# A change to a kernel

A Trainium2 kernel in Tile for eight cores. Each change is traced through the code before it is run; then its result is given, and at the end why.

## The inputs

From the reference program:

~~~python
D_MODEL = 1024
BATCH = 1
SEQ = 2048
DEPTH = 1
CHUNK = 64
N_MIXERS = 4
HEAD_DIM = 64
N_HEADS = D_MODEL // HEAD_DIM
MIX_WIDTH = N_HEADS * HEAD_DIM
A_KV_HEADS = 2
A_WINDOW = 128
A_WINDOW_CHUNKS = A_WINDOW // CHUNK
B_QBLOCK = 128
C_KERNEL = 31
C_CHANNELS = MIX_WIDTH
D_PREV_CHUNKS = 8
D_BAND = D_PREV_CHUNKS + 1
D_MAX_REL = 128
D_REL_SIZE = (CHUNK - 1) + D_MAX_REL + 1
N_MEM = 256
MEM_HEADS = 4
MEM_WIDTH = MEM_HEADS * HEAD_DIM
BRANCH_WIDTH = MIX_WIDTH + MEM_WIDTH
EPS = 1e-6
NEG = -1e30
A_IN = N_HEADS * HEAD_DIM + 2 * A_KV_HEADS * HEAD_DIM
B_IN = 3 * MIX_WIDTH + N_HEADS
C_IN = 2 * C_CHANNELS
D_IN = 3 * MIX_WIDTH
MIXER_IN = (A_IN, B_IN, C_IN, D_IN)
kernel_name = 'hybrid_streaming_encoder_block'
_drawn_inputs = setup_float32
def setup_float32(seed: int = 0) -> dict:
    key = jax.random.key(0)
    ks = jax.random.split(key, 26)
    f32 = jnp.float32
    def nrm(k, shape, scale):
        return jax.random.normal(k, shape, f32) * scale
    def gain(k, shape):
        return 1.0 + 0.1 * jax.random.normal(k, shape, f32)
    nA, nB, nC, nD = (len(range(m, DEPTH, N_MIXERS)) for m in range(N_MIXERS))
    def cols(m):
        return MIXER_IN[m] + MEM_WIDTH + BRANCH_WIDTH
    return {
        'x': nrm(ks[0], (BATCH, SEQ, D_MODEL), 1.0),
        'mem': nrm(ks[1], (BATCH, N_MEM, D_MODEL), 1.0),
        'norm_g': gain(ks[2], (DEPTH, D_MODEL)),
        'mem_q_norm_g': gain(ks[3], (DEPTH, HEAD_DIM)),
        'w_out': nrm(ks[4], (DEPTH, BRANCH_WIDTH, D_MODEL), BRANCH_WIDTH ** -0.5),
        'a_w_in': nrm(ks[5], (nA, D_MODEL, cols(0)), D_MODEL ** -0.5),
        'a_q_norm_g': gain(ks[6], (nA, HEAD_DIM)),
        'a_k_norm_g': gain(ks[7], (nA, HEAD_DIM)),
        'a_sink': nrm(ks[8], (nA, N_HEADS), 0.5),
        'b_w_in': nrm(ks[9], (nB, D_MODEL, cols(1)), D_MODEL ** -0.5),
        'b_f_bias': 1.0 + 0.5 * jax.random.normal(ks[10], (nB, N_HEADS), f32),
        'b_q_norm_g': gain(ks[11], (nB, HEAD_DIM)),
        'b_k_norm_g': gain(ks[12], (nB, HEAD_DIM)),
        'c_w_in': nrm(ks[13], (nC, D_MODEL, cols(2)), D_MODEL ** -0.5),
        'c_pw_bias': nrm(ks[14], (nC, 2 * C_CHANNELS), 0.02),
        'c_dw_w': nrm(ks[15], (nC, C_KERNEL, C_CHANNELS), C_KERNEL ** -0.5),
        'c_dw_bias': nrm(ks[16], (nC, C_CHANNELS), 0.02),
        'c_ln_g': gain(ks[17], (nC, C_CHANNELS)),
        'c_ln_b': nrm(ks[18], (nC, C_CHANNELS), 0.02),
        'd_w_in': nrm(ks[19], (nD, D_MODEL, cols(3)), D_MODEL ** -0.5),
        'd_q_norm_g': gain(ks[20], (nD, HEAD_DIM)),
        'd_k_norm_g': gain(ks[21], (nD, HEAD_DIM)),
        'd_rel_bias': nrm(ks[22], (nD, N_HEADS, D_REL_SIZE), 0.5),
        'mem_norm_g': gain(ks[23], (D_MODEL,)),
        'mem_w_kv': nrm(ks[24], (D_MODEL, 2 * MEM_WIDTH), D_MODEL ** -0.5),
        'mem_k_norm_g': gain(ks[25], (HEAD_DIM,)),
    }
def setup_float32(seed=0):
    import zlib
    import numpy as np
    out = dict(_drawn_inputs(seed))
    spreads = {}
    factors = {'mem_q_norm_g': 8.0,
     'a_q_norm_g': 4.417,
     'a_k_norm_g': 4.775,
     'a_sink': 64.0,
     'mem_norm_g': 8.0,
     'mem_k_norm_g': 8.0}
    for name, (base, spread) in spreads.items():
        noise = np.random.default_rng([zlib.crc32(name.encode()), seed]).standard_normal(out[name].shape)
        drawn = base * np.exp(spread * noise) if base else spread * noise
        out[name] = __import__('jax').numpy.asarray(drawn.astype(out[name].dtype))
    for name, factor in factors.items():
        out[name] = (out[name] * factor).astype(out[name].dtype)
    return out
def setup_inputs():
    return {k: jnp.asarray(v).astype(jnp.bfloat16) for k, v in setup_float32(0).items()}
~~~

## The kernel

This version passes the check below. Lines that stand in the diff are not repeated here, as marked.

~~~python
import ml_dtypes
import numpy as np
import concourse.bass as bass
from concourse import mybir
from concourse.libnrt import (
    PhysicalAddress,
    get_dma_mask_from_physical,
    logical_to_physical_core_id,
)
F32 = mybir.dt.float32
BF = mybir.dt.bfloat16
HF = mybir.dt.float16
AF = mybir.ActivationFunctionType
OP = mybir.AluOpType
# ... lines 15 to 20 stand in the diff
    bf = ml_dtypes.bfloat16
    ident = np.eye(128, dtype=np.float32).astype(bf)
    slopes = 2.0 ** (-8.0 * np.arange(1, 17, dtype=np.float64) / 16)
    diag = np.zeros((64, 16, 64), np.float32)
    for h in range(16):
        diag[np.arange(64), h, np.arange(64)] = -slopes[h]
    q = np.arange(64)[:, None]
    j = np.arange(64)[None, :]
    prev, own = (q + 64 - j).astype(np.float32), np.abs(q - j).astype(np.float32)
    dist = np.zeros((8, 64, 2, 4, 128), np.float32)
    for n in range(4):
        lo, hi = (own, prev) if n % 2 == 0 else (prev, own)
        dist[:, :, :, n, :64] = lo[None, :, None, :]
        dist[:, :, :, n, 64:] = hi[None, :, None, :]
    dist[0, :, :, 0, 64:] = 1e30
    return (
        ident,
        diag.reshape(64, 1024).astype(bf),
        dist.reshape(512, 1024).astype(bf),
    )
def kernel(tc, ins, outs):
    nc = tc.nc
    ident_np, diag_np, dist_np = _tables()
    ident_d = nc.inline_tensor(ident_np, name="ident_t")
    diag_d = nc.inline_tensor(diag_np, name="diag_t")
    dist_d = nc.inline_tensor(dist_np, name="dist_t")
    x2 = ins["x"][0]
    w_in = ins["a_w_in"][0].rearrange("(kb p) c -> p kb c", p=128)
    w_out = ins["w_out"][0].rearrange("(kb p) c -> p kb c", p=128)
    mem2 = ins["mem"][0]
    w_mem = ins["mem_w_kv"].rearrange("(kb p) c -> p kb c", p=128)
    out2 = outs[0][0]
    pid = nc.sync.partition_id()
# ... lines 54 to 94 stand in the diff
        mem_sb = cst.tile([128, 2, 1024], BF, name="mem_sb")
        qTd = cst.tile([128, 4, 16, 64], BF, name="qTd")
        kTd = cst.tile([128, 2, 4, 128], BF, name="kTd")
# ... lines 98 to 189 stand in the diff
            rr = sml.tile([128, 8], F32, name="hrr", tag="hrr")
            nc.scalar.activation(sq[r0:r1, 0 : heads * 64], ps[r0:r1, 0 : heads * 64], AF.Square)
            nc.vector.tensor_reduce(
                ss[r0:r1, 0:heads],
                sq[r0:r1, 0 : heads * 64].rearrange("p (h d) -> p h d", d=64),
                AX.X,
                OP.add,
            )
            nc.vector.tensor_scalar(
                ss[r0:r1, 0:heads], ss[r0:r1, 0:heads], 1.0 / 64, EPS, OP.mult, OP.add
            )
            nc.gpsimd.tensor_tensor(
                rr[r0:r1, 0:heads], ss[r0:r1, 0:heads], mhalf[r0:r1, 0:heads], OP.pow
            )
            return rr
        def hmul(dst, ps, rr):
            h = rr.shape[1]
            nc.vector.tensor_tensor(
                dst.rearrange("p (h d) -> p h d", d=64),
                ps.rearrange("p (h d) -> p h d", d=64),
# ... lines 210 to 217 stand in the diff
                hmul(kn[64:128, 0, :], ps[64:128, 0:128], rr[64:128, 0:2])
                nc.scalar.mul(V[64:128, 0, :], ps[64:128, 128:256], 0.5)
            else:
                tok_proj(ps[:], t, 1024, 1536)
                rr = head_rstd(ps, 0, 128, 8)
# ... lines 223 to 259 stand in the diff
                )
            for j in range(2):
                src = qps[j * 64 : j * 64 + 64, 0:512].rearrange("d (p c q) -> d c p q", p=4, c=2)
                dst = qTd[0:64, 2 * t : 2 * t + 2, 8 * g + j : 8 * g + 8 : 2, :]
                if j:
# ... lines 265 to 299 stand in the diff
                )
# ... lines 301 to 321 stand in the diff
                    nc.tensor.matmul(
                        ps[:, i * 256 : i * 256 + 256],
                        w[:, kb, lo : lo + 128],
                        xT[:, kb, 64:320],
                        start=kb == 0,
                        stop=kb == 7,
                    )
            th = wrk.tile([128, 512], F32, name="th", tag="th")
            nc.scalar.activation(th[:], ps[:], AF.Tanh, scale=0.5)
# ... lines 331 to 337 stand in the diff
            P = wrk.tile([128, k, width], BF, name=f"P{k}", tag="P")
            nc.vector.tensor_reduce(nm[:, 0:k], ps, AX.X, OP.max, negate=True)
            if sink_cols is not None:
                nc.vector.tensor_tensor(nm[:, 0:k], nm[:, 0:k], nsink[:, sink_cols], OP.min)
                es = sml.tile([128, 4], F32, name="es", tag="es")
                nc.vector.tensor_tensor(es[:, 0:k], nm[:, 0:k], sinkc[:, sink_cols], OP.add)
                nc.scalar.activation(es[:, 0:k], es[:, 0:k], AF.Exp)
            for i in range(k):
                nc.scalar.activation(
                    P[:, i, :], ps[:, i, :], AF.Exp, bias=nm[:, i : i + 1], accum_out=sm[:, i : i + 1]
                )
            if sink_cols is not None:
                nc.vector.tensor_tensor(sm[:, 0:k], sm[:, 0:k], es[:, 0:k], OP.add)
            nc.vector.reciprocal(sm[:, 0:k], sm[:, 0:k])
# ... lines 352 to 399 stand in the diff
                        nc.tensor.transpose(
                            pt[:, o : o + 128], P[:, t, kb * 128 : kb * 128 + 128], ident[:]
# ... lines 402 to 446 stand in the diff
                    tgt = PhysicalAddress.from_phys(
# ... lines 448 to 470 stand in the diff
                    inc = 0
                    for r in range(1, 8):
# ... lines 473 to 479 stand in the diff
~~~

## The check

Each version is built for the chip and then run in the instruction-level simulator with its race detector on. The run must end, and the outputs must be finite and agree with the reference within bounds. A version can fail by a data race, a semaphore race, a deadlock, NaN or inf, wrong values, a read of memory that it has not written, or a refusal by the build. The simulator fills memory that was never written with NaN and refuses most reads of bytes that still belong to an earlier tile. Tile gives a tile its slot at its first write; tiles of one tag take their slots in the order in which the code first writes them, while other ready work may be reordered; a deadlock over slots is found when the kernel is built.

## Change 1, to the kernel above

~~~diff
--- before.py
+++ after.py
@@ -15,6 +15,7 @@
 AX = mybir.AxisListType
 ET = mybir.EngineType
 EPS = 1e-6
+WARM = 16
 def input_shard_spec():
     return {}
 def _tables():
@@ -54,41 +55,31 @@
     from contextlib import ExitStack
     with ExitStack() as st:
         cst = st.enter_context(tc.tile_pool(name="cst", bufs=1))
-        wrk = st.enter_context(tc.tile_pool(name="wrk", bufs=2))
-        sml = st.enter_context(tc.tile_pool(name="sml", bufs=4))
-        pp = st.enter_context(tc.psum_pool(name="pp", bufs=3))
+        wrk = st.enter_context(tc.tile_pool(name="wrk", bufs=3))
+        sml = st.enter_context(tc.tile_pool(name="sml", bufs=6))
+        pp = st.enter_context(tc.psum_pool(name="pp", bufs=5))
         tp = st.enter_context(tc.psum_pool(name="tp", bufs=2))
-        ap_ = st.enter_context(tc.psum_pool(name="ap", bufs=2))
         yp = st.enter_context(tc.psum_pool(name="yp", bufs=1))
         recv = cst.tile([128, 2, 2, 8, 512], BF, name="recv")
         yo = cst.tile([128, 2, 2, 512], BF, name="yo")
+        ident = cst.tile([128, 128], BF, name="ident")
+        nc.scalar.dma_start(ident[:], ident_d[:, :])
+        gains = cst.tile([20, 128], BF, name="gains")
+        nc.scalar.dma_start(gains[0:8, :], ins["norm_g"][0].rearrange("(a b) -> a b", b=128))
+        nc.scalar.dma_start(gains[8:16, :], ins["mem_norm_g"].rearrange("(a b) -> a b", b=128))
+        sk = cst.tile([128, 16], BF, name="sk")
+        for i, nm in enumerate(("a_q_norm_g", "a_k_norm_g", "mem_q_norm_g", "mem_k_norm_g")):
+            src = (ins[nm] if nm == "mem_k_norm_g" else ins[nm][0]).rearrange("(a b) -> a b", a=1)
+            nc.scalar.dma_start(
+                gains[16 + i : 17 + i, :].rearrange("p (a b) -> p a b", a=2),
+                src.unsqueeze(1).to_broadcast([1, 2, 64]),
+            )
+        nc.scalar.dma_start(sk[:], ins["a_sink"][0:1, :].to_broadcast([128, 16]))
         x_sb = cst.tile([128, 2, 1024], BF, name="x_sb")
         xh_sb = cst.tile([64, 1024], BF, name="xh_sb")
-        nc.sync.dma_start(
-            x_sb[:], x2[bass.ds(pid * 256, 256), :].rearrange("(t p) c -> p t c", p=128)
-        )
+        for t in range(2):
+            nc.sync.dma_start(x_sb[:, t, :], x2[bass.ds(pid * 256 + t * 128, 128), :])
         nc.sync.dma_start(xh_sb[:], x2[bass.ds(((pid + 7) % 8) * 256 + 192, 64), :])
-        ident = cst.tile([128, 128], BF, name="ident")
-        nc.gpsimd.dma_start(ident[:], ident_d[:, :])
-        identh = cst.tile([128, 128], HF, name="identh")
-        nc.gpsimd.tensor_copy(identh[:], ident[:])
-        gains = cst.tile([16, 128], BF, name="gains")
-        nc.gpsimd.dma_start(
-            gains[0:8, :], ins["norm_g"][0].rearrange("(a b) -> a b", b=128)
-        )
-        nc.gpsimd.dma_start(
-            gains[8:16, :], ins["mem_norm_g"].rearrange("(a b) -> a b", b=128)
-        )
-        hg = cst.tile([128, 4], BF, name="hg")
-        for half in range(2):
-            for i, nm in enumerate(("a_q_norm_g", "a_k_norm_g", "mem_q_norm_g", "mem_k_norm_g")):
-                src = ins[nm] if nm == "mem_k_norm_g" else ins[nm][0]
-                nc.gpsimd.dma_start(
-                    hg[half * 64 : half * 64 + 64, i : i + 1],
-                    src.rearrange("(a b) -> a b", b=1),
-                )
-        sk = cst.tile([128, 16], BF, name="sk")
-        nc.gpsimd.dma_start(sk[:], ins["a_sink"][0:1, :].to_broadcast([128, 16]))
         w = cst.tile([128, 8, 2816], BF, name="w")
         wo = cst.tile([128, 10, 1024], BF, name="wo")
         wm = cst.tile([128, 8, 512], BF, name="wm")
@@ -98,92 +89,68 @@
         def load_w(lo, hi):
             nc.sync.dma_start(w[:, :, lo:hi], w_in[:, :, lo:hi])
         load_w(1024, 1536)
+        load_w(0, 512)
+        nc.sync.dma_start(
+            qTd[64:128, 0, :, :].rearrange("p a b -> p (a b)"), diag_d[:, :]
+        )
         nc.sync.dma_start(
             kTd[64:128, :, :, :].rearrange("p a b c -> p (a b c)"),
             dist_d[bass.ds(pid * 64, 64), :],
         )
-        nc.sync.dma_start(
-            qTd[64:128, 0, :, :].rearrange("p a b -> p (a b)"), diag_d[:, :]
-        )
-        load_w(0, 512)
         load_w(512, 1024)
+        load_w(1536, 2176)
         nc.sync.dma_start(mem_sb[:], mem2.rearrange("(t p) c -> p t c", p=128))
         nc.sync.dma_start(wm[:], w_mem[:, :, :])
-        load_w(1536, 2176)
         load_w(2176, 2816)
         nc.sync.dma_start(wo[:, 0:5, :], w_out[:, 0:5, :])
         nc.sync.dma_start(wo[:, 5:10, :], w_out[:, 5:10, :])
         mhalf = cst.tile([128, 16], F32, name="mhalf")
         nc.gpsimd.memset(mhalf[:], -0.5)
-        for n in range(1, 4):
-            nc.gpsimd.tensor_copy(qTd[64:128, n, :, :], qTd[64:128, 0, :, :])
+        identh = cst.tile([128, 128], HF, name="identh")
+        nc.vector.tensor_copy(identh[:], ident[:])
+        scr = cst.tile([128, 512], BF, name="scr")
+        nc.gpsimd.memset(scr[:], 0.0)
+        gT = cst.tile([128, 20], F32, name="gT")
+        gqk = cst.tile([128, 2], F32, name="gqk")
         sinkc = cst.tile([128, 8], F32, name="sinkc")
-        nc.gpsimd.tensor_copy(sinkc[0:64, :], sk[0:64, 0:16:2])
-        nc.gpsimd.tensor_copy(sinkc[64:128, :], sk[64:128, 1:16:2])
         nsink = cst.tile([128, 8], F32, name="nsink")
-        nc.gpsimd.tensor_scalar(nsink[:], sinkc[:], -1.0, None, OP.mult)
-        gqk = cst.tile([128, 2], F32, name="gqk")
-        hgf = cst.tile([128, 4], F32, name="hgf")
-        nc.gpsimd.tensor_copy(hgf[:], hg[:])
-        for i in range(2):
-            nc.vector.scalar_tensor_tensor(
-                gqk[:, i : i + 1],
-                hgf[:, 2 * i : 2 * i + 1],
-                0.125,
-                hgf[:, 2 * i + 1 : 2 * i + 2],
-                OP.mult,
-                OP.mult,
-            )
-        gT_ps = tp.tile([128, 1024], BF, name="tp_t", tag="tp")
-        nc.tensor.transpose(gT_ps[:, 0:16], gains[:], ident[0:16, 0:16])
-        gT = cst.tile([128, 16], F32, name="gT")
-        nc.vector.tensor_copy(gT[:], gT_ps[:, 0:16])
-        def rstd_of(ss, n, scale, tag):
-            p = ss.shape[0]
-            ms = sml.tile([128, 16], F32, name=tag + "_ms", tag="ms")
-            o = sml.tile([128, 16], F32, name=tag + "_r", tag="rr")
-            return ms, o
-        def rstd(dst, ss, scale):
-            nc.vector.tensor_scalar(ss, ss, scale, EPS, OP.mult, OP.add)
-            nc.gpsimd.tensor_tensor(
-                dst, ss, mhalf[0 : ss.shape[0], 0 : ss.shape[1]]
-                if ss.shape[0] == 128 or True
-                else None, OP.pow
-            )
-        def norm_rows(src, rows, tag):
+        def bank(dt=F32):
+            return pp.tile([128, 512] if dt == F32 else [128, 1024], dt, name="pp_t", tag="pp")
+        def tbank(dt):
+            return tp.tile([128, 512] if dt == F32 else [128, 1024], dt, name="tp_t", tag="tp")
+        def rstd_rows(src, rows, tag, eng):
             junk = wrk.tile([128, 1024], BF, name="junk", tag="junk")
             ss = sml.tile([128, 1], F32, name=tag + "ss", tag="ss")
             r = sml.tile([128, 1], F32, name=tag + "r", tag="r")
-            nc.scalar.activation(
-                junk[0:rows, :], src, AF.Square, scale=1.0 / 32, accum_out=ss[0:rows, :]
-            )
+            if eng == "act":
+                nc.scalar.activation(
+                    junk[0:rows, :], src, AF.Square, scale=1.0 / 32, accum_out=ss[0:rows, :]
+                )
+            else:
+                nc.vector.scalar_tensor_tensor(
+                    junk[0:rows, :], src, 1.0 / 1024, src, OP.mult, OP.mult, accum_out=ss[0:rows, :]
+                )
             nc.vector.tensor_scalar(ss[0:rows, :], ss[0:rows, :], EPS, None, OP.add)
             nc.gpsimd.tensor_tensor(r[0:rows, :], ss[0:rows, :], mhalf[0:rows, 0:1], OP.pow)
-            xn = wrk.tile([128, 1024], HF, name=tag + "xn", tag=tag + "xn", bufs=1)
-            nc.vector.tensor_scalar(xn[0:rows, :], src, r[0:rows, :], None, OP.mult)
-            return xn
-        xn = [norm_rows(x_sb[:, t, :], 128, f"x{t}") for t in range(2)]
-        xnh = norm_rows(xh_sb[:], 64, "xh")
+            d = cst.tile([128, 128], HF, name=tag + "diag")
+            nc.vector.tensor_scalar(d[0:rows, 0:rows], identh[0:rows, 0:rows], r[0:rows, :], None, OP.mult)
+            return d
         xT = cst.tile([128, 8, 320], HF, name="xT")
-        for kb in range(8):
-            ps = tp.tile([128, 1024], HF, name="tp_t", tag="tp")
-            c = slice(kb * 128, kb * 128 + 128)
-            nc.tensor.transpose(ps[:, 64:192], xn[0][:, c], identh[:])
-            nc.tensor.transpose(ps[:, 192:320], xn[1][:, c], identh[:])
-            nc.tensor.transpose(ps[:, 0:64], xnh[0:64, c], identh[0:64, 0:64])
-            if kb % 2:
-                nc.scalar.activation(xT[:, kb, :], ps[:, 0:320], AF.Copy, scale=gT[:, kb : kb + 1])
-            else:
-                nc.vector.tensor_scalar(xT[:, kb, :], ps[:, 0:320], gT[:, kb : kb + 1], None, OP.mult)
-        def tok_proj(ps_ap, t, lo, hi):
-            cols = slice(0, 64) if t < 0 else slice(64 + t * 128, 192 + t * 128)
-            for kb in range(8):
-                nc.tensor.matmul(
-                    ps_ap, xT[:, kb, cols], w[:, kb, lo:hi], start=kb == 0, stop=kb == 7
-                )
+        mT = cst.tile([128, 8, 256], HF, name="mT")
         V = cst.tile([128, 4, 128], BF, name="V")
         kn = cst.tile([128, 3, 128], BF, name="kn")
         mqn = cst.tile([128, 2, 256], HF, name="mqn")
+        qn = cst.tile([128, 2, 2, 512], BF, name="qn")
+        mqT = cst.tile([128, 2, 256], HF, name="mqT")
+        mkn = cst.tile([128, 2, 256], HF, name="mkn")
+        mv = cst.tile([128, 2, 256], BF, name="mv")
+        mkT = cst.tile([128, 2, 256], HF, name="mkT")
+        sg = cst.tile([128, 10, 256], BF, name="sg")
+        ygT = cst.tile([128, 10, 256], BF, name="ygT")
+        def warm(n):
+            ps = yp.tile([128, 512], F32, name="y_ps", tag="yp")
+            for _ in range(n):
+                nc.tensor.matmul(ps[:], scr[:, 0:128], scr[:], start=True, stop=True)
         def head_rstd(ps, r0, r1, heads):
             sq = wrk.tile([128, 512], F32, name="sq", tag="sq")
             ss = sml.tile([128, 8], F32, name="hss", tag="hss")
@@ -210,8 +177,39 @@
                 rr.unsqueeze(2).to_broadcast([rr.shape[0], h, 64]),
                 OP.mult,
             )
-        for t in (-1, 0, 1):
-            ps = pp.tile([128, 512], F32, name="pp_t", tag="pp")
+        def tok_proj(ps_ap, t, lo, hi):
+            cols = slice(0, 64) if t < 0 else slice(64 + t * 128, 192 + t * 128)
+            for kb in range(8):
+                nc.tensor.matmul(
+                    ps_ap, xT[:, kb, cols], w[:, kb, lo:hi], start=kb == 0, stop=kb == 7
+                )
+        def gains_t():
+            ps = tbank(BF)
+            nc.tensor.transpose(ps[:, 0:20], gains[:], ident[0:20, 0:20])
+            nc.vector.tensor_copy(gT[:], ps[:, 0:20])
+            for i in range(2):
+                nc.vector.scalar_tensor_tensor(
+                    gqk[:, i : i + 1],
+                    gT[:, 16 + 2 * i : 17 + 2 * i],
+                    0.125,
+                    gT[:, 17 + 2 * i : 18 + 2 * i],
+                    OP.mult,
+                    OP.mult,
+                )
+        def x_t(kb, diags):
+            ps = bank() if kb % 2 else tbank(F32)
+            c = slice(kb * 128, kb * 128 + 128)
+            for t in range(2):
+                nc.tensor.matmul(
+                    ps[:, 64 + t * 128 : 192 + t * 128], x_sb[:, t, c], diags[t][:], start=True, stop=True
+                )
+            nc.tensor.matmul(ps[:, 0:64], xh_sb[:, c], diags[2][0:64, 0:64], start=True, stop=True)
+            if kb % 2:
+                nc.scalar.activation(xT[:, kb, :], ps[:, 0:320], AF.Copy, scale=gT[:, kb : kb + 1])
+            else:
+                nc.vector.tensor_scalar(xT[:, kb, :], ps[:, 0:320], gT[:, kb : kb + 1], None, OP.mult)
+        def kv(t):
+            ps = bank()
             if t < 0:
                 tok_proj(ps[64:128, 0:256], t, 1024, 1280)
                 rr = head_rstd(ps, 64, 128, 2)
@@ -223,37 +221,43 @@
                 hmul(kn[:, 1 + t, :], ps[:, 0:128], rr[:, 0:2])
                 hmul(mqn[:, t, :], ps[:, 256:512], rr[:, 4:8])
                 nc.scalar.mul(V[:, 2 * t + 1, :], ps[:, 128:256], 0.5)
-                nc.scalar.mul(V[0:64, 2 * t, :], ps[0:64, 128:256], 0.5)
+                nc.gpsimd.tensor_copy(V[0:64, 2 * t, :], V[0:64, 2 * t + 1, :])
                 if t == 0:
-                    nc.scalar.mul(V[64:128, 2, :], ps[64:128, 128:256], 0.5)
-        kps = tp.tile([128, 1024], BF, name="tp_t", tag="tp")
-        nc.tensor.transpose(kps[:, 0:64], kn[64:128, 0, :], ident[64:128, 64:128])
-        for t in range(2):
-            nc.tensor.transpose(kps[:, 64 + t * 128 : 192 + t * 128], kn[:, 1 + t, :], ident[:])
-        for g in range(2):
-            r = slice(g * 64, g * 64 + 64)
-            sc = gqk[r, 0:1]
-            ev = kps[r, 64:320].rearrange("p (a b c) -> p a b c", a=2, b=2)
-            for rep in range(2):
+                    nc.gpsimd.tensor_copy(V[64:128, 2, :], V[64:128, 1, :])
+        def k_t():
+            kps = tbank(BF)
+            nc.tensor.transpose(kps[:, 0:64], kn[64:128, 0, :], ident[64:128, 64:128])
+            for t in range(2):
+                nc.tensor.transpose(kps[:, 64 + t * 128 : 192 + t * 128], kn[:, 1 + t, :], ident[:])
+            for g in range(2):
+                r = slice(g * 64, g * 64 + 64)
+                sc = gqk[r, 0:1]
+                ev = kps[r, 64:320].rearrange("p (a b c) -> p a b c", a=2, b=2)
+                for rep in range(2):
+                    nc.vector.tensor_scalar(
+                        kTd[0:64, g, rep:4:2, 0:64], ev[:, :, 0, :], sc, None, OP.mult
+                    )
                 nc.vector.tensor_scalar(
-                    kTd[0:64, g, rep:4:2, 0:64], ev[:, :, 0, :], sc, None, OP.mult
-                )
-            nc.vector.tensor_scalar(
-                kTd[0:64, g, 1:3, 64:128],
-                kps[r, 128:192].unsqueeze(1).to_broadcast([64, 2, 64]),
-                sc,
-                None,
-                OP.mult,
-            )
-            nc.vector.tensor_scalar(kTd[0:64, g, 0, 64:128], kps[r, 0:64], sc, None, OP.mult)
-            nc.vector.tensor_scalar(kTd[0:64, g, 3, 64:128], kps[r, 256:320], sc, None, OP.mult)
-        qn = cst.tile([128, 2, 2, 512], BF, name="qn")
+                    kTd[0:64, g, 1:3, 64:128],
+                    kps[r, 128:192].unsqueeze(1).to_broadcast([64, 2, 64]),
+                    sc,
+                    None,
+                    OP.mult,
+                )
+                nc.vector.tensor_scalar(
+                    kTd[0:64, g, 0:4:3, 64:128],
+                    kps[r, 0:512].rearrange("p (a b) -> p a b", a=2)[:, :, 0:64],
+                    sc,
+                    None,
+                    OP.mult,
+                )
         def q_block(t, g):
-            ps = pp.tile([128, 512], F32, name="pp_t", tag="pp")
+            ps = bank()
             tok_proj(ps[:], t, g * 512, g * 512 + 512)
             rr = head_rstd(ps, 0, 128, 8)
             hmul(qn[:, t, g, :], ps[:], rr[:, 0:8])
-            qps = tp.tile([128, 1024], BF, name="tp_t", tag="tp")
+        def q_t(t, g):
+            qps = tbank(BF)
             for p in range(4):
                 nc.tensor.transpose(
                     qps[:, p * 128 : p * 128 + 128], qn[:, t, g, p * 128 : p * 128 + 128], ident[:]
@@ -265,35 +269,32 @@
                     nc.vector.tensor_copy(dst, src)
                 else:
                     nc.scalar.copy(dst, src)
-        for g in range(2):
+        def mq_t():
             for t in range(2):
-                q_block(t, g)
-        mqT = cst.tile([128, 2, 256], HF, name="mqT")
-        for t in range(2):
-            ps = tp.tile([128, 1024], HF, name="tp_t", tag="tp")
-            for p in range(2):
-                nc.tensor.transpose(
-                    ps[:, p * 128 : p * 128 + 128], mqn[:, t, p * 128 : p * 128 + 128], identh[:]
-                )
-            nc.scalar.copy(
-                mqT[:, :, t * 128 : t * 128 + 128], ps[:, 0:256].rearrange("p (a b) -> p a b", a=2)
-            )
-        mn = [norm_rows(mem_sb[:, t, :], 128, f"m{t}") for t in range(2)]
-        mT = cst.tile([128, 8, 256], HF, name="mT")
-        for kb in range(8):
-            ps = tp.tile([128, 1024], HF, name="tp_t", tag="tp")
-            for t in range(2):
-                nc.tensor.transpose(
-                    ps[:, t * 128 : t * 128 + 128], mn[t][:, kb * 128 : kb * 128 + 128], identh[:]
-                )
-            nc.vector.tensor_scalar(
-                mT[:, kb, :], ps[:, 0:256], gT[:, 8 + kb : 9 + kb], None, OP.mult
-            )
-        mkn = cst.tile([128, 2, 256], HF, name="mkn")
-        mv = cst.tile([128, 2, 256], BF, name="mv")
-        mkT = cst.tile([128, 2, 256], HF, name="mkT")
-        for t in range(2):
-            ps = pp.tile([128, 512], F32, name="pp_t", tag="pp")
+                ps = tbank(HF)
+                for p in range(2):
+                    nc.tensor.transpose(
+                        ps[:, p * 128 : p * 128 + 128], mqn[:, t, p * 128 : p * 128 + 128], identh[:]
+                    )
+                nc.scalar.copy(
+                    mqT[:, :, t * 128 : t * 128 + 128], ps[:, 0:256].rearrange("p (a b) -> p a b", a=2)
+                )
+        def m_t(md, kbs):
+            for kb in kbs:
+                ps = tbank(F32)
+                for t in range(2):
+                    nc.tensor.matmul(
+                        ps[:, t * 128 : t * 128 + 128],
+                        mem_sb[:, t, kb * 128 : kb * 128 + 128],
+                        md[t][:],
+                        start=True,
+                        stop=True,
+                    )
+                nc.vector.tensor_scalar(
+                    mT[:, kb, :], ps[:, 0:256], gT[:, 8 + kb : 9 + kb], None, OP.mult
+                )
+        def mkv(t):
+            ps = bank()
             for kb in range(8):
                 nc.tensor.matmul(
                     ps[:], mT[:, kb, t * 128 : t * 128 + 128], wm[:, kb, :], start=kb == 0, stop=kb == 7
@@ -301,21 +302,23 @@
             rr = head_rstd(ps, 0, 128, 4)
             hmul(mkn[:, t, :], ps[:, 0:256], rr[:, 0:4])
             nc.scalar.mul(mv[:, t, :], ps[:, 256:512], 0.5)
-            ps2 = tp.tile([128, 1024], HF, name="tp_t", tag="tp")
-            for p in range(2):
-                nc.tensor.transpose(
-                    ps2[:, p * 128 : p * 128 + 128], mkn[:, t, p * 128 : p * 128 + 128], identh[:]
-                )
-            nc.vector.tensor_scalar(
-                mkT[:, :, t * 128 : t * 128 + 128],
-                ps2[:, 0:256].rearrange("p (a b) -> p a b", a=2),
-                gqk[:, 1:2],
-                None,
-                OP.mult,
-            )
-        sg = cst.tile([128, 10, 256], BF, name="sg")
-        for b in range(0, 10, 2):
-            ps = pp.tile([128, 512], F32, name="pp_t", tag="pp")
+        def mk_t():
+            for t in range(2):
+                ps2 = tbank(HF)
+                for p in range(2):
+                    nc.tensor.transpose(
+                        ps2[:, p * 128 : p * 128 + 128], mkn[:, t, p * 128 : p * 128 + 128], identh[:]
+                    )
+                nc.vector.tensor_scalar(
+                    mkT[:, :, t * 128 : t * 128 + 128],
+                    ps2[:, 0:256].rearrange("p (a b) -> p a b", a=2),
+                    gqk[:, 1:2],
+                    None,
+                    OP.mult,
+                )
+        def gate(i2):
+            b = 2 * i2
+            ps = bank()
             for i in range(2):
                 lo = 1536 + (b + i) * 128
                 for kb in range(8):
@@ -331,7 +334,6 @@
             nc.vector.scalar_tensor_tensor(
                 sg[:, b : b + 2, :].rearrange("p a b -> p (a b)"), th[:], 1.0, ps[:], OP.add, OP.mult
             )
-        ygT = cst.tile([128, 10, 256], BF, name="ygT")
         def softmax(ps, k, width, sink_cols):
             nm = sml.tile([128, 4], F32, name="nm", tag="nm")
             sm = sml.tile([128, 4], F32, name="sm", tag="sm")
@@ -352,48 +354,57 @@
             for i in range(k):
                 nc.vector.tensor_scalar(P[:, i, :], P[:, i, :], sm[:, i : i + 1], None, OP.mult)
             return P
-        def mix_unit(n, g, yT):
-            ps = ap_.tile([128, 4, 128], F32, name="s_ps", tag="ap")
+        def mix_s(n, g):
+            ps = bank()
+            v = ps[:].rearrange("p (a b) -> p a b", a=4)
             for i in range(4):
                 p = 4 * g + i
                 nc.tensor.matmul(
-                    ps[:, i, :],
+                    v[:, i, :],
                     qTd[:, n, 2 * p : 2 * p + 2, :].rearrange("k a b -> k (a b)"),
                     kTd[:, g, n, :],
                     start=True,
                     stop=True,
                 )
-            P = softmax(ps[:], 4, 128, slice(4 * g, 4 * g + 4))
-            pt = tp.tile([128, 1024], BF, name="tp_t", tag="tp")
+            return softmax(v, 4, 128, slice(4 * g, 4 * g + 4))
+        def mix_y(n, g, P):
+            pt = tbank(BF)
             for i in range(4):
                 nc.tensor.transpose(pt[:, i * 128 : i * 128 + 128], P[:, i, :], ident[:])
             PT = wrk.tile([128, 4, 128], BF, name="PT", tag="PT")
             nc.scalar.copy(PT[:].rearrange("p a b -> p (a b)"), pt[:, 0:512])
+            return PT
+        def mix_pv(n, g, PT):
+            ym = yp.tile([128, 512], F32, name="y_ps", tag="yp")
+            yv = ym[:, 0:256].rearrange("p (a b) -> p a b", a=4)
             for j in range(2):
                 nc.tensor.matmul(
-                    yT[j * 64 : j * 64 + 64, 4 * g : 4 * g + 4, :],
+                    yv[j * 64 : j * 64 + 64, :, :],
                     V[:, n, g * 64 : g * 64 + 64],
                     PT[:, :, j * 64 : j * 64 + 64],
                     start=True,
                     stop=True,
                 )
-        def mem_pair(pr):
-            ym = yp.tile([128, 8, 64], F32, name="y_ps", tag="yp")
-            ymv = ym[:].rearrange("p a b -> p (a b)")[:, 0:256]
-            pss = [ap_.tile([128, 2, 256], F32, name="s_ps", tag="ap") for _ in range(2)]
+            o = slice(n * 64, n * 64 + 64)
+            b = slice(4 * g, 4 * g + 4)
+            nc.vector.tensor_tensor(ygT[:, b, o], yv, sg[:, b, o], OP.mult)
+        def mem_s(pr):
+            pss = [bank() for _ in range(2)]
             for t in range(2):
                 for j in range(2):
                     r = slice(j * 64, j * 64 + 64)
                     nc.tensor.matmul(
-                        pss[j][:, t, :],
+                        pss[j][:, t * 256 : t * 256 + 256],
                         mqT[r, pr, t * 128 : t * 128 + 128],
                         mkT[r, pr, :],
                         start=True,
                         stop=True,
                     )
-            for j in range(2):
-                P = softmax(pss[j][:], 2, 256, None)
-                pt = tp.tile([128, 1024], BF, name="tp_t", tag="tp")
+            return [softmax(p[:].rearrange("p (a b) -> p a b", a=2), 2, 256, None) for p in pss]
+        def mem_y(Ps):
+            out = []
+            for P in Ps:
+                pt = tbank(BF)
                 for kb in range(2):
                     for t in range(2):
                         o = (kb * 2 + t) * 128
@@ -402,45 +413,109 @@
                         )
                 PT = wrk.tile([128, 4, 128], BF, name="PT", tag="PT")
                 nc.scalar.copy(PT[:].rearrange("p a b -> p (a b)"), pt[:, 0:512])
-                h = 2 * pr + j
-                for kb in range(2):
+                out.append(PT)
+            return out
+        def mem_pv(pr, PTs):
+            ym = yp.tile([128, 512], F32, name="y_ps", tag="yp")
+            for kb in range(2):
+                for j in range(2):
+                    h = 2 * pr + j
                     nc.tensor.matmul(
-                        ymv[j * 64 : j * 64 + 64, :],
+                        ym[j * 64 : j * 64 + 64, 0:256],
                         mv[:, kb, h * 64 : h * 64 + 64],
-                        PT[:, kb * 2 : kb * 2 + 2, :].rearrange("p a b -> p (a b)"),
+                        PTs[j][:, kb * 2 : kb * 2 + 2, :].rearrange("p a b -> p (a b)"),
                         start=kb == 0,
                         stop=kb == 1,
                     )
-            nc.vector.tensor_tensor(ygT[:, 8 + pr, :], ymv, sg[:, 8 + pr, :], OP.mult)
-        for pr in range(2):
-            mem_pair(pr)
-        for t in range(2):
-            for c in range(2):
-                n = 2 * t + c
-                yT = yp.tile([128, 8, 64], F32, name="y_ps", tag="yp")
-                for g in range(2):
-                    mix_unit(n, g, yT)
-                nc.vector.tensor_tensor(
-                    ygT[:, 0:8, n * 64 : n * 64 + 64],
-                    yT[:],
-                    sg[:, 0:8, n * 64 : n * 64 + 64],
-                    OP.mult,
-                )
-            for hf in range(2):
-                ps = pp.tile([128, 512], F32, name="pp_t", tag="pp")
-                for kb in range(10):
-                    nc.tensor.matmul(
-                        ps[:],
-                        ygT[:, kb, t * 128 : t * 128 + 128],
-                        wo[:, kb, hf * 512 : hf * 512 + 512],
-                        start=kb == 0,
-                        stop=kb == 9,
-                    )
-                nc.vector.tensor_tensor(
-                    yo[:, t, hf, :], ps[:], x_sb[:, t, hf * 512 : hf * 512 + 512], OP.add
-                )
+            nc.vector.tensor_tensor(ygT[:, 8 + pr, :], ym[:, 0:256], sg[:, 8 + pr, :], OP.mult)
+        def outp(t, hf):
+            ps = bank()
+            for kb in range(10):
+                nc.tensor.matmul(
+                    ps[:],
+                    ygT[:, kb, t * 128 : t * 128 + 128],
+                    wo[:, kb, hf * 512 : hf * 512 + 512],
+                    start=kb == 0,
+                    stop=kb == 9,
+                )
+            nc.vector.tensor_tensor(
+                yo[:, t, hf, :], ps[:], x_sb[:, t, hf * 512 : hf * 512 + 512], OP.add
+            )
+        with tc.manual_schedule(engines={ET.PE}):
+            warm(WARM)
+            gains_t()
+            dg = [
+                rstd_rows(x_sb[:, 0, :], 128, "x0", "act"),
+                rstd_rows(x_sb[:, 1, :], 128, "x1", "dve"),
+                rstd_rows(xh_sb[:], 64, "xh", "act"),
+            ]
+            for n in range(1, 4):
+                nc.gpsimd.tensor_copy(qTd[64:128, n, :, :], qTd[64:128, 0, :, :])
+            nc.gpsimd.tensor_copy(sinkc[0:64, :], sk[0:64, 0:16:2])
+            nc.gpsimd.tensor_copy(sinkc[64:128, :], sk[64:128, 1:16:2])
+            nc.gpsimd.tensor_scalar(nsink[:], sinkc[:], -1.0, None, OP.mult)
+            for kb in range(8):
+                x_t(kb, dg)
+            kv(0)
+            kv(1)
+            kv(-1)
+            q_block(0, 0)
+            k_t()
+            q_block(1, 0)
+            q_t(0, 0)
+            q_block(0, 1)
+            P0 = mix_s(0, 0)
+            q_t(1, 0)
+            q_block(1, 1)
+            P1 = mix_s(1, 0)
+            q_t(0, 1)
+            mq_t()
+            gate(0)
+            T0 = mix_y(0, 0, P0)
+            P2 = mix_s(0, 1)
+            q_t(1, 1)
+            gate(1)
+            mix_pv(0, 0, T0)
+            T1 = mix_y(1, 0, P1)
+            P3 = mix_s(1, 1)
+            md = [rstd_rows(mem_sb[:, t, :], 128, f"m{t}", ("act", "dve")[t]) for t in range(2)]
+            gate(2)
+            mix_pv(1, 0, T1)
+            T2 = mix_y(0, 1, P2)
+            m_t(md, range(0, 4))
+            mix_pv(0, 1, T2)
+            T3 = mix_y(1, 1, P3)
+            m_t(md, range(4, 8))
+            mix_pv(1, 1, T3)
+            mkv(0)
+            mkv(1)
+            P4 = mix_s(2, 0)
+            gate(3)
+            mk_t()
+            M0 = mem_s(0)
+            gate(4)
+            T4 = mix_y(2, 0, P4)
+            P5 = mix_s(3, 0)
+            N0 = mem_y(M0)
+            mix_pv(2, 0, T4)
+            M1 = mem_s(1)
+            mem_pv(0, N0)
+            T5 = mix_y(3, 0, P5)
+            P6 = mix_s(2, 1)
+            mix_pv(3, 0, T5)
+            N1 = mem_y(M1)
+            P7 = mix_s(3, 1)
+            mem_pv(1, N1)
+            outp(0, 0)
+            T6 = mix_y(2, 1, P6)
+            T7 = mix_y(3, 1, P7)
+            mix_pv(2, 1, T6)
+            mix_pv(3, 1, T7)
+            outp(0, 1)
+            outp(1, 0)
+            outp(1, 1)
         out_v = out2.rearrange("(r t p) (h c) -> t h p r c", r=8, t=2, p=128, h=2)
-        with tc.collective(replica_groups=[list(range(8))], shared_outs=[recv[:]], sems=2) as cc:
+        with tc.collective(replica_groups=[list(range(8))], shared_outs=[recv[:]], sems=4) as cc:
             for arm in tc.SwitchCoreId([ET.Pool, ET.SP]):
                 rank = arm.logical % 8
                 if rank:
@@ -448,23 +523,17 @@
                         logical_to_physical_core_id(arm.logical - rank, arm.node_id_4),
                         node_id=arm.node_id_4,
                     )
+                    mask = get_dma_mask_from_physical(arm.pa.phys, tgt.phys)
                     for t in range(2):
-                        cc.remote_dma(
-                            recv[:, t, :, rank, :] if False else recv[:, t, 0, rank, :],
-                            yo[:, t, 0, :],
-                            remote_sem=cc.sems[t],
-                            pid=tgt.pnc,
-                            routing_id=tgt.rid,
-                            dma_engine_mask=get_dma_mask_from_physical(arm.pa.phys, tgt.phys),
-                        )
-                        cc.remote_dma(
-                            recv[:, t, 1, rank, :],
-                            yo[:, t, 1, :],
-                            remote_sem=cc.sems[t],
-                            pid=tgt.pnc,
-                            routing_id=tgt.rid,
-                            dma_engine_mask=get_dma_mask_from_physical(arm.pa.phys, tgt.phys),
-                        )
+                        for hf in range(2):
+                            cc.remote_dma(
+                                recv[:, t, hf, rank, :],
+                                yo[:, t, hf, :],
+                                remote_sem=cc.sems[2 * t + hf],
+                                pid=tgt.pnc,
+                                routing_id=tgt.rid,
+                                dma_engine_mask=mask,
+                            )
                 else:
                     cc.wait_entry_barrier(synchronizes=[recv[:]])
                     me = logical_to_physical_core_id(arm.logical, arm.node_id_4)
@@ -473,7 +542,7 @@
                         src = logical_to_physical_core_id(arm.logical + r, arm.node_id_4)
                         inc += bin(get_dma_mask_from_physical(src, me)).count("1")
                     for t in range(2):
-                        cc.wait_inc(cc.sems[t], 2 * inc, acquire=[recv[:, t]])
                         for hf in range(2):
+                            cc.wait_inc(cc.sems[2 * t + hf], inc, acquire=[recv[:, t, hf]])
                             nc.sync.dma_start(out_v[t, hf][:, 1:8], recv[:, t, hf, 1:8, :])
                             nc.sync.dma_start(out_v[t, hf][:, 0], yo[:, t, hf, :])
~~~

### Trace

1. The hunks, in order.
- `WARM = 16` is added.
- Pools: `wrk` 2 to 3, `sml` 4 to 6, `pp` 3 to 5 PSUM slots; `ap_` is removed; `tp` stays 2 and `yp` 1.
- Loads: `ident`, `gains` (now 20 rows) and `sk` go to the scalar queue; `hg` is removed; `x_sb` is loaded in two DMAs; weight loads are reordered.
- Setup: `identh` moves to vector; `scr` is new; `gT` becomes [128,20]; `norm_rows` becomes `rstd_rows`, which returns a diagonal matrix.
- Projections become functions: `gains_t`, `x_t`, `kv`, `k_t`, `q_t`, `mq_t`, `m_t`, `mkv`, `mk_t`, `gate`.
- Attention splits into `mix_s`, `mix_y`, `mix_pv`, `mem_s`, `mem_y`, `mem_pv`, plus `outp`.
- A body under `tc.manual_schedule(engines={ET.PE})` calls them in a new order.
- Collective: `sems` 2 to 4, one per (t, hf), each wait for `inc`.

2. PSUM space. Slots are 5 + 2 + 1 = 8, each at most 2 KiB: [128,512] F32 is 2048 bytes, as is [128,1024] BF or HF. The Trainium skill's PSUM page gives 8 banks of 2 KiB per partition, so this fits exactly.

3. Gains. `gains[16 + i : 17 + i, :]` viewed as [1,2,64] receives each 64-value gain twice, from a [1,2,64] broadcast. The transpose of 20 rows puts the gains of a_q, a_k, mem_q and mem_k in columns 16 to 19 of `gT`, doubled over 128 partitions. `gqk[:, 0]` is column 16 × 0.125 × column 17, and `gqk[:, 1]` is column 18 × 0.125 × column 19. These match the removed `hgf` products, and all 20 rows are written before the transpose.

4. Normalisation. `x_t` computes `x_sb[:, t, c].T @ diag(r)`, that is, transposed x scaled per token. Columns 0:64 come from `xh`, 64:192 and 192:320 from the two tiles; the evacuation reads exactly 0:320. For `xh`, only `d[0:64, 0:64]` is written, and only `diags[2][0:64, 0:64]` is read. The vector branch multiplies src by 1/1024 and src; the scalar branch squares src/32; the two sums agree. Nothing unwritten is read.

5. `kv`. For t = 0, `V[:, 1, :]` is written from PSUM, then GpSimd copies SBUF rows 0:64 to `V[0:64, 0]` and rows 64:128 to `V[64:128, 2]`. For t = 1, `V[0:64, 2]` comes from `V[0:64, 3]`. Partitions do not shift, and GpSimd touches no PSUM. `kv(-1)` fills `V[64:128, 0]`. All four blocks are complete.

6. `k_t`. `kps[r, 0:512]` split as a=2 and sliced 0:64 gives columns 0:64 and 256:320, destined for `kTd` entries 0 and 3 through `0:4:3`. The removed lines wrote the same pairs. The view spans unwritten columns, but the slice reads none of them.

7. Slots of `P`, three of them. P0, P1 and P2 occupy all; P3 needs P0 free, and `T0 = mix_y(0, 0, P0)` stands before `P3 = mix_s(1, 1)`. P4 and the two tiles of M0 occupy three after T2 and T3 have read their inputs. P5 follows `T4 = mix_y(2, 0, P4)`. M1 follows `N0 = mem_y(M0)`, and P6 follows T5. No wait on `P` points forward in PE order.

8. Slots of `PT`, also three. T4 with the two of N0 is the peak, and earlier ones have been read by their `mix_pv`. T5 is followed by its `mix_pv` before N1. T6 and T7 come after `mem_pv(1, N1)`. No cycle here.

9. `yp`, one slot. The warm tile has no reader and is followed by `mix_pv(0, 0, T0)`. Each later `y_ps` needs the preceding vector multiply into `ygT`, whose other operand is `sg`. Which calls of `gate` precede each multiply?

10. `gate(i2)` sets `b = 2 * i2` and writes `sg[:, b : b + 2, :]`: gate(0) blocks 0–1, gate(1) 2–3, gate(2) 4–5, gate(3) 6–7, gate(4) 8–9. `mix_pv` sets `b = slice(4 * g, 4 * g + 4)` and does `nc.vector.tensor_tensor(ygT[:, b, o], yv, sg[:, b, o], OP.mult)`.
- `mix_pv(0, 0, T0)` reads blocks 0–3, after gate(0) and gate(1). Good.
- `mix_pv(1, 0, T1)` reads the same blocks. Good.
- `mix_pv(0, 1, T2)` reads blocks 4–7. Before it stand gate(0), gate(1) and gate(2) only. The code then runs `T3`, `m_t(md, range(4, 8))`, `mix_pv(1, 1, T3)`, `mkv(0)`, `mkv(1)`, `P4 = mix_s(2, 0)`, and only then `gate(3)`.

So `sg[:, 6:8, 0:64]` is read before anything has written it.

11. Could scheduling put gate(3) first? Dependencies follow the order in which code is traced. The multiply is traced first, so no write of blocks 6–7 exists for it to depend on; gate(3)'s later write instead must wait for this read. In addition, PE order is fixed as written: the gate(3) matmuls follow the PE part of `mix_pv(1, 1, T3)`, and that tile needs the sole `yp` slot released by the multiply of `mix_pv(0, 1)`. The early read is therefore certain on every schedule.

12. Are those bytes written otherwise? `sg` is a `cst` tile of 10 × 256 BF, and its only printed writer is the `scalar_tensor_tensor` in `gate`. The removed code ran all five gate blocks before any attention unit. Here the bytes have no writer, so they hold the NaN fill. `mix_pv(1, 1, T3)` reads columns 64:128 of blocks 6–7 in the same state. The products would put NaN into `ygT[:, 6:8, 0:128]`, which `outp(0, 0)` contracts into every column of its half.

13. Remaining reads. `mem_pv(0)` and `mem_pv(1)` read blocks 8–9 after gate(4). `mix_pv(2, 1)` and `mix_pv(3, 1)` follow gate(3). `outp(0, 0)` follows all n = 0, 1 units and both memory pairs; `outp(1, 0)` follows n = 2, 3. In `mem_pv`, the two interleaved accumulation groups write partitions 0:64 and 64:128; the PSUM page says groups in different quadrants of one bank are independent, so the interleave is sound.

14. Collective. Each semaphore now takes one remote DMA per sender, and each wait asks for `inc` instead of `2 * inc` over two. Each wait acquires the same `recv[:, t, hf]` that its senders write. The counts agree.

15. Weighing. Space, slots, accumulation groups and semaphore counts close. One fault is certain on every schedule: `mix_pv(0, 1, T2)` reads gate blocks 6 and 7, which gate(3) writes only later. It is met as a read of never-written memory, and NaN in the output is its consequence. The forecast is failure by that read, with the NaN category as the nearest alternative.

Verdict before the run: it reads memory that it has not written, or goes out of bounds (chance of passing: 3 in 100).

### Result

The version read memory that it had not written, or went out of bounds.

~~~text
concourse.bass_interp.WorkerFailure: Worker process crashed during simulation: 1 (exit code 1), 2 (exit code 1), 3 (exit code 1), 4 (exit code 1), 5 (exit code 1), 6 (exit code 1), 7 (exit code 1), 8 (exit code 1)
Worker 1 raised RuntimeError: Attempt to read data for sbuf tensor sg_169 (id: 36) accessed memory that's partially uninitialized
(The other workers' errors are in this exception's `raised`, and on stderr.)
~~~

## Trying a fix

Steps 10 to 12 found this fault. The tensor `sg_169` of the message is `sg`; its uninitialized part is blocks 6 and 7, which `mix_pv(0, 1, T2)` reads before `gate(3)`. The repair moves `gate(3)` next to `gate(2)`, ahead of both early readers.

~~~diff
--- before.py
+++ after.py
@@ -481,4 +481,5 @@
             md = [rstd_rows(mem_sb[:, t, :], 128, f"m{t}", ("act", "dve")[t]) for t in range(2)]
             gate(2)
+            gate(3)
             mix_pv(1, 0, T1)
             T2 = mix_y(0, 1, P2)
@@ -491,5 +492,4 @@
             mkv(1)
             P4 = mix_s(2, 0)
-            gate(3)
             mk_t()
             M0 = mem_s(0)
~~~

Blocks 0 to 7 are now written before `mix_pv(0, 1, T2)`, and 8 and 9 still come before `mem_pv`. The moved call needs only `xT`, `w` and one `pp` slot, whose earlier readers need no later PE work, so no slot cycle forms. Space is unchanged. The main risk is a second fault that the first one stopped from showing, in the memory attention or the collective; steps 13 and 14 argue against it. Chance of passing: 89 in 100.

The patched version passed the check.

The run confirms that with `gate(3)` beside `gate(2)` the check passes; the patched version was not run on a chip. It cures the fault. It gives up `gate(3)` as PE work between `mix_s(2, 0)` and `mk_t()`; by the code, directly before `mix_pv(0, 1, T2)` would also serve, but that was not run. The forecast's "needs only `xT`, `w` and one `pp` slot" is false: `gate` also takes one of the three `th` slots.

## Why change 1 failed

The check refuses most reads of memory that no instruction has written, the `sg` operand of this vector multiply among them. A read can depend only on writes traced before it, so a later writer of the same slice waits for the read instead of supplying it.

In the passing kernel the loop `for b in range(0, 10, 2)` filled all of `sg` before any attention unit, which protected every multiply into `ygT`.

A chip would be harmed (not run): the code multiplies by leftover SBUF bytes, and `outp(0, 0)` and `outp(0, 1)` sum the products into the outputs.

The trace in hindsight. The forecast was right, by the right cause. Step 10 decided it by listing which blocks each `gate` call fills before each `mix_pv`; step 11 settled that no schedule helps. Both hold. The result settles that the fault is met as a refused read, not as NaN in an output, the alternative left open in step 15. The patched version passes with the slot counts, the interleaved `mem_pv` groups and the four semaphores unchanged, so the build and the simulator accept them together, as steps 2, 7, 8, 13 and 14 expected; it settles nothing about a chip.

To carry over. When a loop that fills a whole tile is broken into calls interleaved with its consumers, list for each consumer the slice it reads and the calls traced before it, since a writer traced later cannot supply that read.
